# A change to a kernel

A Trainium2 kernel in Tile for eight cores. Each change is traced through the code before it is run; then its result is given, and at the end why.

## The inputs

From the reference program:

~~~python
D_MODEL = 1024
BATCH = 1
SEQ = 1024
DEPTH = 1
D_MIX = D_MODEL
D_ATTN = D_MIX // 2
D_POOL = D_MIX - D_ATTN
N_DIFF_HEADS = 4
DIFF_QK_DIM = D_ATTN // (2 * N_DIFF_HEADS)
DIFF_V_DIM = 2 * DIFF_QK_DIM
POOL_WINDOWS = (2, 4, 8, 16)
N_POOL_GROUPS = len(POOL_WINDOWS)
POOL_GROUP_DIM = D_POOL // N_POOL_GROUPS
D_IN_PROJ = 3 * D_ATTN + D_POOL
N_EXPERTS = 32
TOP_K = 4
D_FF = D_MODEL
SWIGLU_LIMIT = 7.0
SWIGLU_ALPHA = 1.702
Q_BLOCK = 128
MOE_BLOCK = 128
RMS_EPS = 1e-5
kernel_name = "hymba_style_diffattn_pool_moe_block"
_drawn_inputs = setup_float32
def setup_float32(seed: int = 0) -> dict:
    key = jax.random.key(0)
    ks = jax.random.split(key, 24)
    f32 = jnp.float32
    L = DEPTH
    def nrm(k, shape, scale):
        return jax.random.normal(k, shape, f32) * scale
    return {
        "x": nrm(ks[0], (BATCH, SEQ, D_MODEL), 1.0),
        "norm1_g": 1.0 + nrm(ks[1], (L, D_MODEL), 0.02),
        "w_in": nrm(ks[2], (L, D_MODEL, D_IN_PROJ), D_MODEL ** -0.5),
        "lambda_q1": nrm(ks[3], (L, DIFF_QK_DIM), 0.1),
        "lambda_k1": nrm(ks[4], (L, DIFF_QK_DIM), 0.1),
        "lambda_q2": nrm(ks[5], (L, DIFF_QK_DIM), 0.1),
        "lambda_k2": nrm(ks[6], (L, DIFF_QK_DIM), 0.1),
        "subln_g": 1.0 + nrm(ks[7], (L, DIFF_V_DIM), 0.02),
        "w_pool": nrm(ks[8], (L, N_POOL_GROUPS, POOL_GROUP_DIM, POOL_GROUP_DIM), POOL_GROUP_DIM ** -0.5),
        "b_pool": nrm(ks[9], (L, N_POOL_GROUPS, POOL_GROUP_DIM), 0.01),
        "pool_scale": 1.0 + nrm(ks[10], (L, D_POOL), 0.02),
        "w_out": nrm(ks[11], (L, D_MIX, D_MODEL), D_MIX ** -0.5),
        "norm2_g": 1.0 + nrm(ks[12], (L, D_MODEL), 0.02),
        "router_w": nrm(ks[13], (L, D_MODEL, N_EXPERTS), D_MODEL ** -0.5),
        "router_b": nrm(ks[14], (L, N_EXPERTS), 0.01),
        "w_gate": nrm(ks[15], (L, N_EXPERTS, D_MODEL, D_FF), D_MODEL ** -0.5),
        "b_gate": nrm(ks[16], (L, N_EXPERTS, D_FF), 0.01),
        "w_up": nrm(ks[17], (L, N_EXPERTS, D_MODEL, D_FF), D_MODEL ** -0.5),
        "b_up": nrm(ks[18], (L, N_EXPERTS, D_FF), 0.01),
        "w_down": nrm(ks[19], (L, N_EXPERTS, D_FF, D_MODEL), D_FF ** -0.5),
        "b_down": nrm(ks[20], (L, N_EXPERTS, D_MODEL), 0.01),
        "final_g": 1.0 + nrm(ks[21], (D_MODEL,), 0.02),
    }
def setup_float32(seed=0):
    import zlib
    import numpy as np
    out = dict(_drawn_inputs(seed))
    spreads = {}
    factors = {'lambda_q2': 34.365,
     'b_gate': 8.0,
     'b_up': 22.425,
     'b_down': 8.0,
     'final_g': 7.554,
     'b_pool': 2.893}
    for name, (base, spread) in spreads.items():
        noise = np.random.default_rng([zlib.crc32(name.encode()), seed]).standard_normal(out[name].shape)
        drawn = base * np.exp(spread * noise) if base else spread * noise
        out[name] = __import__('jax').numpy.asarray(drawn.astype(out[name].dtype))
    for name, factor in factors.items():
        out[name] = (out[name] * factor).astype(out[name].dtype)
    return out
def setup_inputs():
    return {k: jnp.asarray(v).astype(jnp.bfloat16) for k, v in setup_float32(0).items()}
~~~

## The kernel

This version passes the check below. Parts that the changes do not touch are left out, as marked.

~~~python
import contextlib
import ml_dtypes
import numpy as np
import concourse.bass as bass
from concourse import mybir
from concourse.kernels.custom_comms.operand import get_peer_info
from concourse.libnrt import PhysicalAddress
BF = mybir.dt.bfloat16
F32 = mybir.dt.float32
HF = mybir.dt.float16
I32 = mybir.dt.int32
ALU = mybir.AluOpType
ACTF = mybir.ActivationFunctionType
AX = mybir.AxisListType
GROUPS = [list(range(8))]
ENGS = [mybir.EngineType.PE, mybir.EngineType.DVE, mybir.EngineType.Activation, mybir.EngineType.SP,
        mybir.EngineType.Pool]
CAP = 256
TRASH = 1024
NEG = -1.0e30
def input_shard_spec():
    four = ("core_a", "core_b")
    return {
        "w_pool": (None, four, None, None),
        "b_pool": (None, four, None),
        "pool_scale": (None, four),
    }
C_ME, C_TRI, C_ONE, C_IOTA, C_PB = 0, 128, 256, 384, 640
N_COMMON = C_PB + 8 * 4 * 5
D_MO, D_M, D_OH = 0, 128, 896
D_TIE, D_ID = D_OH + 8, D_OH + 32
N_CORE = D_ID + 18
# ... lines 33 to 63 left out
def kernel(tc, ins, outs):
# ... lines 65 to 70 left out
    hbuf = nc.dram_tensor("hbuf", [1024 + 256, 1024], BF)
    hcopy = nc.dram_tensor("hcopy", [1024, 1024], BF)
    es = contextlib.ExitStack()
    with es:
# ... lines 75 to 79 left out
        def after(inst, first):
            tc.add_manual_dep(inst.ins, first.ins.name,
                              mybir.DependencyInfo(mybir.DependencyClass.Sync, mybir.DependencyReason.DATA),
                              reason="bulk loads stay behind the exchanges")
        rows = pa.tile([128, 128], BF, name="rows")
        nc.vector.memset(rows[:], 0.0)
        nc.sync.dma_start(rows[0:8, :], ins["norm1_g"][0].rearrange("(k p) -> k p", p=128))
        identt = cst.tile([128, 128], BF, name="identt")
        nc.scalar.dma_start(identt[:], t_ident[:, :])
        ident = identt[:]
        identh_ = cst.tile([128, 128], HF, name="identh_")
        nc.vector.tensor_copy(identh_[:], ident)
        identh = identh_[:]
        X = pa.tile([128, 8, 1024], BF, name="X", tag="X")
        W = pa.tile([128, 8, 4, 128], BF, name="W")
# ... lines 95 to 99 left out
        def load_x(e):
            for j in range(4):
                (nc.sync if j % 2 == 0 else nc.scalar).dma_start(X[:, e * 4 + j, :], xv[e, :, j, :])
        def load_wi(f):
            nc.sync.dma_start(W[:, :, f, :], wv[bass.ds(head, 1), :, :, f, :].rearrange("o p k c -> (o p) k c"))
# ... lines 105 to 109 left out
        def row(r, n, src):
            nc.gpsimd.dma_start(rows[r:r + n, :], src)
# ... lines 112 to 115 left out
        brows = pa.tile([128, 2, 128], BF, name="brows")
# ... lines 117 to 120 left out
        core = cst.tile([128, N_CORE], BF, name="core")
        nc.sync.dma_start(core[:], t_core[bass.ds(pid * 128, 128), :])
        common = cst.tile([128, N_COMMON], BF, name="common")
        nc.sync.dma_start(common[:], t_common[:, :])
        ones = common[:, C_ONE:C_ONE + 128]
        lamt = cst.tile([128, 4, 64], BF, name="lamt")
        for n, key in enumerate(("lambda_q1", "lambda_k1", "lambda_q2", "lambda_k2")):
            nc.gpsimd.dma_start(lamt[:, n, :], ins[key][:, :].to_broadcast([128, 64]))
        wpool = cst.tile([128, 128], BF, name="wpool")
        nc.gpsimd.dma_start(wpool[:], ins["w_pool"][0, 0])
        xo = mid.tile([128, 1024], BF, name="xo")
# ... lines 132 to 134 left out
        g2b = mid.tile([128, 1024], BF, name="g2b")
        nc.sync.dma_start(g2b[:], ins["norm2_g"][:, :].to_broadcast([128, 1024]))
        rw = mid.tile([128, 8, 32], BF, name="rw")
        nc.sync.dma_start(rw[:], ins["router_w"][0].rearrange("(k p) e -> p k e", p=128))
        rbb = mid.tile([128, 32], BF, name="rbb")
        nc.sync.dma_start(rbb[:], ins["router_b"][:, :].to_broadcast([128, 32]))
        wout = wp.tile([128, 8, 1024], BF, name="wout", tag="R", bufs=1)
# ... lines 142 to 144 left out
        zero = cst.tile([128, 512], BF, name="zero")
        nc.gpsimd.memset(zero[:], 0.0)
        wts, dyn = {}, {}
        def plan():
            for e in range(4):
# ... lines 150 to 155 left out
                for kind, q in [(kind, q) for q in range(4) for kind in "gu"] + [("d", q) for q in range(4)]:
                    cq = slice(q * 256, q * 256 + 256)
                    if (e, kind) == (1, "d"):
                        whole = whole or wp.tile([128, 8, 1024], BF, name="wd1", tag="R", bufs=1)
                        t = whole[:, :, cq]
                    else:
                        t = wp.tile([128, 8, 256], BF, name=f"w{kind}{e}{q}", tag="w")[:]
# ... lines 163 to 167 left out
        loader = plan()
        def pieces(n, gate=None):
            for _ in range(n):
                d = next(loader, None)
                if d is not None and gate is not None:
                    after(d, gate)
# ... lines 174 to 176 left out
        def big(shape, dt, name):
            return ps.tile(shape, dt, name=name, tag="big", bufs=2)
        def one(shape, dt, name):
            return ps.tile(shape, dt, name=name, tag="one", bufs=3)
        mhalf = cst.tile([128, 8], F32, name="mhalf")
        nc.gpsimd.memset(mhalf[:], -0.5)
        def rsqrt(dst, src, n, inv, scale=1.0):
            t = cst.tile([128, 8], F32, name="rs_t", bufs=3)
            nc.vector.tensor_scalar(t[:, :n], src, inv * scale, 1e-5 * scale, ALU.mult, ALU.add)
            nc.gpsimd.tensor_tensor(dst, t[:, :n], mhalf[:, :n], ALU.pow)
        gp = one([128, 8], BF, "gp")
        nc.tensor.transpose(gp[:], rows[0:8, :], ident[0:8, 0:8])
        g1 = cst.tile([128, 8], F32, name="g1")
        nc.vector.tensor_scalar(g1[:], gp[:], 1 / 16, None, ALU.mult)
        def junk():
            return pa.tile([128, 1024], BF, name="junk", tag="Em", bufs=4)
        ss = pa.tile([128, 8], F32, name="ss")
        rstd = pa.tile([128, 8], F32, name="rstd")
        hT = pa.tile([128, 2, 8, 512], HF, name="hT")
# ... lines 196 to 215 left out
        KVU = pa.tile([128, 8, 384], HF, name="KVU")
        kT = pa.tile([128, 2, 512], HF, name="kT")
        q0 = pa.tile([128, 512], HF, name="q0")
        q1 = pa.tile([128, 512], HF, name="q1")
# ... lines 220 to 245 left out
        rq = pa.tile([128, 4], F32, name="rq")
        nc.vector.tensor_scalar(rq[:], rstd[:, bass.ds(par * 4, 4)], 0.125, None, ALU.mult)
        nrq = pa.tile([128, 4], F32, name="nrq")
        nc.vector.tensor_scalar(nrq[:], rq[:], -1.0, None, ALU.mult)
        lt = cst.tile([128, 2, 64], F32, name="lt")
        nc.gpsimd.tensor_tensor(lt[:, 0], lamt[:, 0], lamt[:, 1], ALU.mult)
        nc.gpsimd.tensor_tensor(lt[:, 1], lamt[:, 2], lamt[:, 3], ALU.mult)
        ls = cst.tile([128, 2], F32, name="ls")
        nc.vector.tensor_reduce(ls[:], lt[:], AX.X, ALU.add)
        le = cst.tile([128, 2], F32, name="le")
        nc.scalar.activation(le[:], ls[:], ACTF.Exp)
        nlam = cst.tile([128, 1], F32, name="nlam")
        nc.vector.scalar_tensor_tensor(nlam[:], le[:, 1:2], -0.2, le[:, 0:1], ALU.add, ALU.subtract)
        SA = pa.tile([128, 8, 64], HF, name="SA")
        SP = pa.tile([128, 8, 64], HF, name="SP")
        so = pa.tile([128, 4], F32, name="so")
        ro = pa.tile([128, 4], F32, name="ro")
        def projvu(e):
            for j2 in range(2):
                vp = one([128, 2, 256], F32, "vp")
                for jj in range(2):
                    j = 2 * j2 + jj
                    n = e * 4 + j
                    for k in range(8):
                        nc.tensor.matmul(vp[:, jj, :], hT[:, e, k, j * 128:(j + 1) * 128], W[:, k, 2:4, :],
                                         start=k == 0, stop=k == 7)
                    nc.scalar.activation(KVU[:, n, 128:384], vp[:, jj, :], ACTF.Copy, scale=rstd[:, n:n + 1])
        st = {}
        O = ps.tile([128, 4, 128], F32, name="O")
        def scores(i):
            n = (i + 1) * 128
            qs = slice(i * 128, n)
            mx = pa.tile([128, 2], F32, name="mx", bufs=3)
            nb = pa.tile([128, 2], F32, name="nb", bufs=3)
            sm = pa.tile([128, 2], F32, name="sm", bufs=4)
            r = pa.tile([128, 2], F32, name="r", bufs=4)
            if i < 2:
                both = big([128, 2, 2, 256], F32, "S")
                Ss = [both[:, 0], both[:, 1]]
            else:
                Ss = [big([128, 2, 512], F32, "S")[:] for _ in range(2)]
            Es = []
            for m, qm in enumerate((q0, q1)):
                S = Ss[m]
                for e, mask in enumerate((common[:, C_ME:C_ME + 128], core[:, D_MO:D_MO + 128])):
                    nc.tensor.matmul(S[:, e, 0:n], qm[:, qs], kT[:, e, 0:n], start=True, stop=False)
                    nc.tensor.matmul(S[:, e, qs], ident, mask, start=False, stop=True)
                if i >= 2:
                    nc.vector.tensor_reduce(mx[:, m:m + 1], S[:, :, 0:n], AX.XY, ALU.max)
                    nc.vector.tensor_scalar(nb[:, m:m + 1], mx[:, m:m + 1], nrq[:, i:i + 1], None, ALU.mult)
            if i < 2:
                nc.vector.tensor_reduce(mx[:], both[:, :, :, 0:n], AX.XY, ALU.max)
                nc.vector.tensor_scalar(nb[:], mx[:], nrq[:, i:i + 1], None, ALU.mult)
            for m in range(2):
                Em = pa.tile([128, 2, 512], HF, name="Em", tag="Em", bufs=4)
                ex_ = nc.scalar.activation(Em[:, :, 0:n], Ss[m][:, :, 0:n], ACTF.Exp, bias=nb[:, m:m + 1],
                                           scale=rq[:, i:i + 1], accum_out=sm[:, m:m + 1])
                Es.append(Em)
            nc.vector.reciprocal(r[:], sm[:])
            rr = pa.tile([128, 1], F32, name="rr", bufs=4)
            nc.vector.scalar_tensor_tensor(rr[:], r[:, 1:2], sm[:, 0:1], nlam[:], ALU.mult, ALU.mult)
            D = pa.tile([128, 128], HF, name="D", bufs=3)
            nc.vector.tensor_scalar(D[:], ident, rr[:], None, ALU.mult)
            st[i] = (Es[0], Es[1], D, r[:, 0:1])
            return ex_
        def av(i):
            n = (i + 1) * 128
            E0, E1, D, r0 = st[i]
            ATs = pa.tile([128, 2, 512], HF, name="ATs", bufs=2)
            for e in range(2):
                AT = one([128, 512], F32, "AT")
                for j in range(i + 1):
                    js = slice(j * 128, (j + 1) * 128)
                    nc.tensor.matmul(AT[:, js], E0[:, e, js], ident, start=True, stop=False)
                    nc.tensor.matmul(AT[:, js], E1[:, e, js], D[:], start=False, stop=True)
                (nc.scalar.copy if e else nc.vector.tensor_copy)(ATs[:, e, 0:n], AT[:, 0:n])
            for e in range(2):
                for j in range(i + 1):
                    nc.tensor.matmul(O[:, i, :], ATs[:, e, j * 128:(j + 1) * 128], KVU[:, e * 4 + j, 128:256],
                                     start=e == 0 and j == 0, stop=e == 1 and j == i)
            nc.scalar.activation(jo[:], O[:, i, :], ACTF.Square, scale=r0, accum_out=so[:, i:i + 1])
        jo = pa.tile([128, 128], BF, name="jo")
        def subln(lo, hi):
            rsqrt(ro[:, lo:hi], so[:, lo:hi], hi - lo, 1 / 128)
            OT = one([128, 4, 128], HF, "OT")
            for i in range(lo, hi):
                On = pa.tile([128, 128], HF, name="On", bufs=3)
                nc.vector.tensor_scalar(On[:], O[:, i, :], ro[:, i:i + 1], st[i][3], ALU.mult, ALU.mult)
                nc.tensor.transpose(OT[:, i, :], On[:], identh)
            return nc.scalar.mul(SA[:, 2 * lo:2 * hi, :], OT[:, lo:hi, :].rearrange("p i (d c) -> p (i d) c", d=2), sg[:])
        def pooling():
            zp = one([128, 4, 128], F32, "zp")
            for i in range(4):
                mm = [(j, c) for j, c in ((i, 4 if i == 0 else 0), (4 + i, 5 if i == 0 else 1))]
                if i:
                    mm += [(i - 1, 2), (3 + i, 3)]
                for t, (j, c) in enumerate(mm):
                    nc.tensor.matmul(zp[:, i, :], KVU[:, j, 256:384], core[:, D_M + c * 128:D_M + (c + 1) * 128],
                                     start=t == 0, stop=t == len(mm) - 1)
            zs = pa.tile([128, 512], HF, name="zs")
            nc.vector.tensor_copy(zs[:], zp[:].rearrange("p a b -> p (a b)"))
            yp = one([128, 512], F32, "yp")
            nc.tensor.matmul(yp[:], wpool[:], zs[:], start=True, stop=True)
            nc.scalar.activation(SP[:], yp[:].rearrange("p (d c) -> p d c", d=8), ACTF.Identity,
                                 bias=pbs[:], scale=psc)
        RB = mid.tile([128, 2, 8, 64], HF, name="RB")
        scores(3)
        projvu(0)
        scores(2)
        projvu(1)
        cp = one([128, 128], BF, "cp")
        nc.tensor.transpose(cp[:], rows[:], ident)
        cols = cst.tile([128, 128], F32, name="cols")
        nc.vector.tensor_copy(cols[:], cp[:])
        bp2 = one([128, 2, 128], BF, "bp2")
        for a in range(2):
            nc.tensor.transpose(bp2[:, a, :], brows[:, a, :], ident)
        cand = cst.tile([128, 2, 128], BF, name="cand")
        nc.scalar.copy(cand[:], bp2[:])
        sg = cst.tile([128, 1], F32, name="sg")
        nc.gpsimd.tensor_scalar_mul(sg[:], cols[:, R_SG:R_SG + 1], 0.8)
        psc = cols[:, R_PS:R_PS + 1]
        pbs = cst.tile([128, 1], F32, name="pbs")
        nc.gpsimd.tensor_tensor(pbs[:], psc, cols[:, R_BP:R_BP + 1], ALU.mult)
        av(3)
        scores(1)
        gate = scores(0)
        av(2)
        pooling()
        pieces(3, gate)
        av(1)
        av(0)
        subln(2, 4)
        sa = subln(0, 2)
        with tc.collective(replica_groups=GROUPS, shared_outs=[RB[:]], sems=2) as cc:
            inc_p = cc.remote_dma_broadcast_einops(RB[:, 1], SP[:], remote_sem=cc.sems[0],
                                                   rearrange="R p S c -> S p R c")
            inc_a = cc.remote_dma_broadcast_einops(RB[:, 0], SA[:], remote_sem=cc.sems[1],
                                                   rearrange="R p S c -> S p R c")
            cc.wait_inc(cc.sems[0], inc_p, acquire=[RB[:, 1]])
            op = big([128, 1024], F32, "op")
            for f in (4, 5, 6, 7):
                for half in range(2):
                    hs = slice(half * 512, half * 512 + 512)
                    c = f % 4
                    nc.tensor.matmul(op[:, hs], RB[:, 1, 2 * c:2 * c + 2, :].rearrange("p r c -> p (r c)"),
                                     wout[:, f, hs], start=f == 4, stop=False)
            cc.wait_inc(cc.sems[1], inc_a, acquire=[RB[:, 0]])
        pieces(5, sa)
        identf = cst.tile([128, 128], F32, name="identf")
        nc.gpsimd.tensor_copy(identf[:], ident)
        rwg = mid.tile([128, 8, 32], F32, name="rwg")
        nc.gpsimd.tensor_tensor(rwg[:], rw[:], cols[:, R_G2:R_G2 + 8].unsqueeze(2).to_broadcast([128, 8, 32]), ALU.mult)
        x1 = mid.tile([128, 1024], F32, name="x1")
        s2 = mid.tile([128, 2], F32, name="s2")
        xx = pa.tile([128, 2, 1024], F32, name="xx", tag="X")
        x1T, xg1 = xx[:, 0].rearrange("p (k c) -> p k c", k=8), xx[:, 1]
        for half in range(2):
            hs = slice(half * 512, half * 512 + 512)
            for c in range(4):
                nc.tensor.matmul(op[:, hs], RB[:, 0, 2 * c:2 * c + 2, :].rearrange("p r c -> p (r c)"),
                                 wout[:, c, hs], start=False, stop=c == 3)
        for half in range(2):
            hs = slice(half * 512, half * 512 + 512)
            nc.vector.tensor_tensor(x1[:, hs], op[:, hs], xo[:, hs], ALU.add)
            nc.scalar.activation(junk()[:, hs], x1[:, hs], ACTF.Square, scale=1 / 32, accum_out=s2[:, half:half + 1])
        t2 = mid.tile([128, 1], F32, name="t2")
        nc.vector.tensor_scalar(t2[:], s2[:, 0:1], s2[:, 1:2], 1e-5, ALU.add, ALU.add)
        r2 = mid.tile([128, 1], F32, name="r2")
# ... lines 415 to 422 left out
        h2 = mid.tile([128, 1024], BF, name="h2")
        nc.vector.tensor_scalar(h2[:, 0:512], xg1[:, 0:512], r2[:], None, ALU.mult)
        nc.scalar.activation(h2[:, 512:1024], xg1[:, 512:1024], ACTF.Copy, scale=r2[:])
        Gall = mid.tile([128, 8, 32], F32, name="Gall")
        with tc.collective(replica_groups=GROUPS, shared_outs=[hbuf[0:1024, :], Gall[:]], sems=2) as cc:
            inc_h = cc.remote_dma_broadcast_einops(hbuf[0:1024, 0:512], h2[:, 0:512], remote_sem=cc.sems[0],
                                                   repeat="R p n -> S (R p) n")
            lp = one([128, 32], F32, "lp")
            for k in range(8):
                nc.tensor.matmul(lp[:], x1T[:, k, :], rwg[:, k, :], start=k == 0, stop=k == 7)
            lg = mid.tile([128, 32], F32, name="lg")
            nc.vector.scalar_tensor_tensor(lg[:], lp[:], r2[:], rbb[:], ALU.mult, ALU.add)
            v8 = mid.tile([128, 8], F32, name="v8")
            nc.vector.max(v8[:], lg[:])
            nv = mid.tile([128, 1], F32, name="nv")
            nc.vector.tensor_scalar(nv[:], v8[:, 0:1], -1.0, None, ALU.mult)
            ex = mid.tile([128, 32], F32, name="ex")
            exi = nc.scalar.activation(ex[:], lg[:], ACTF.Exp, bias=nv[:])
            nc.vector.tensor_copy(v8[:, 4:8], v8[:, 0:1].to_broadcast([128, 4]))
            rest = mid.tile([128, 32], F32, name="rest")
            nc.vector.match_replace(rest[:], v8[:], lg[:], -3.0e38)
            G = mid.tile([128, 32], F32, name="G")
            nc.vector.tensor_tensor(G[:], rest[:], lg[:], ALU.not_equal)
            er = mid.tile([128, 1], F32, name="er")
# ... lines 447 to 449 left out
            with tc.issue_after(exi.ins):
                nc.scalar.activation(nv[:], nv[:], ACTF.Silu)
            inc_g = cc.remote_dma_broadcast_einops(Gall[:], G[:], remote_sem=cc.sems[1],
                                                   repeat="R p e -> S p R e")
            inc_h += cc.remote_dma_broadcast_einops(hbuf[0:1024, 512:1024], h2[:, 512:1024], remote_sem=cc.sems[0],
                                                    repeat="R p n -> S (R p) n")
            cc.wait_inc(cc.sems[1], inc_g, acquire=[Gall[:]])
            cc.wait_inc(cc.sems[0], inc_h, acquire=[hbuf[0:1024, :]])
        ps_cm.__exit__(None, None, None)
        pa_cm.__exit__(None, None, None)
        mo = es.enter_context(tc.sbuf_pool(name="mo", bufs=1))
        pm = es.enter_context(tc.psum_pool(name="pm", bufs=1))
        Gl = mo.tile([128, 8, 4], F32, name="Gl")
        got = nc.vector.tensor_copy(Gl[:, :, 0:2], Gall[:, :, bass.ds(pid * 4, 2)])
        pieces(2, got)
        fgb = mo.tile([128, 1024], BF, name="fgb")
        nc.sync.dma_start(fgb[:], ins["final_g"][:].unsqueeze(0).to_broadcast([128, 1024]))
        bdn = mo.tile([128, 1024], BF, name="bdn")
        nc.gpsimd.memset(bdn[:], 0.0)
        nc.sync.dma_start(bdn[0:32, :], ins["b_down"][0])
        mask = mo.tile([128, 8, 4], BF, name="mask")
        maskall = mo.tile([128, 8, 32], BF, name="maskall")
        R5 = mo.tile([128, 8, 4, 5], BF, name="R5")
        nc.gpsimd.tensor_copy(R5[:].rearrange("p a b c -> p (a b c)"), common[:, C_PB:C_PB + 160])
        posm = mo.tile([128, 4, 8], F32, name="posm")
        left = mo.tile([128, 4], I32, name="left")
        words = mo.tile([128, 2], I32, name="words")
        cts = mo.tile([128, 4], F32, name="cts")
        def tables(lo):
            sl = slice(lo, lo + 2)
            nc.vector.tensor_scalar(mask[:, :, sl], Gl[:, :, sl], 0.0, None, ALU.is_gt)
            pp = pm.tile([128, 8, 2], F32, name="pp", tag="s", bufs=1)
            nc.tensor.matmul(pp[:], common[:, C_TRI:C_TRI + 128], mask[:, :, sl], start=True, stop=False)
            for b in range(7):
                nc.tensor.matmul(pp[:, b + 1:8, :], ones, mask[:, b:b + 1, sl].to_broadcast([128, 7 - b, 2]),
                                 start=False, stop=b == 6)
            nc.vector.tensor_tensor(posm[:, sl, :], pp[:].rearrange("p b s -> p s b"),
                                    mask[:, :, sl].rearrange("p b s -> p s b"), ALU.mult)
            nc.vector.tensor_copy(R5[:, :, sl, 3], Gl[:, :, sl])
            nc.vector.tensor_tensor(R5[:, :, sl, 4], Gl[:, :, sl], R5[:, :, sl, 3], ALU.subtract)
        def width_word(lo, flag):
            wf = mo.tile([128, 2], F32, name="wf", bufs=2)
            nc.vector.tensor_scalar(wf[:], cts[:, lo:lo + 2], 32.0, float(CAP), ALU.max, ALU.min)
            wd = mo.tile([128, 1], F32, name="wd", bufs=2)
            nc.vector.scalar_tensor_tensor(wd[:], wf[:, 1:2], 256.0, wf[:, 0:1], ALU.mult, ALU.add)
            if flag is None:
                nc.vector.tensor_scalar(words[:, lo // 2:lo // 2 + 1], wd[:], -257.0, None, ALU.add)
            else:
                nc.vector.scalar_tensor_tensor(words[:, lo // 2:lo // 2 + 1], wd[:], -257.0, flag, ALU.add, ALU.add)
        tables(0)
        iota = common[:, C_IOTA:C_IOTA + CAP]
        toff = mo.tile([128, 2], F32, name="toff")
        nc.gpsimd.iota(toff[:], [[128, 2]], base=TRASH, channel_multiplier=1, allow_small_or_imprecise_dtypes=True)
        idxs, gsl, xgs = {}, {}, {}
        def select(pos, r5, src, split):
            Sel = mo.tile([128, 8, CAP], BF, name="Sel", bufs=2)
            lp2 = pm.tile([128, 2, 5], F32, name="lp2", tag="s", bufs=1)
            ls2 = mo.tile([128, 2, 5], F32, name="ls2", bufs=5)
            ig = mo.tile([128, 2], I32, name="ig", bufs=5)
            xg = []
            for ts in ((0,), (1,)) if split else ((0, 1),):
                lo, hi = ts[0], ts[-1] + 1
# ... lines 512 to 520 left out
                for t in ts:
                    g = mo.tile([128, 1024], BF, name="xg", bufs=8)
                    last = nc.gpsimd.indirect_dma_start(
                        g[:], None, src[:, :], bass.IndirectOffsetOnAxis(ap=ig[:, t:t + 1], axis=0))
                    xg.append(g)
            tv = mo.tile([128, 2], F32, name="tv", bufs=5)
            nc.vector.tensor_scalar(tv[:], ls2[:, :, 2], -1.0, 1.0, ALU.mult, ALU.add)
            isx = mo.tile([128, 2], I32, name="isx", bufs=5)
            nc.vector.tensor_tensor(tv[:], tv[:], toff[:], ALU.mult)
            dv = nc.vector.tensor_tensor(isx[:], tv[:], ig[:], ALU.add)
            gs = mo.tile([128, 2], F32, name="gs", bufs=5)
            nc.vector.tensor_tensor(gs[:], ls2[:, :, 3], ls2[:, :, 4], ALU.add)
            nc.vector.tensor_scalar(gs[:], gs[:], 1 / 1.702, None, ALU.mult)
            return xg, isx, gs, last, pe, dv
        def lists(e):
            xgs[e], idxs[e], gsl[e], last, pe, dv = select(posm[:, e, :], R5[:, :, e, :], hbuf, e == 0)
            return last, pe, dv
        def xpose(xg):
            xT = mo.tile([128, 8, CAP], BF, name="xT", bufs=2)
            for t in range(2):
                tp = pm.tile([128, 8, 128], BF, name="tpx", tag="tp", bufs=2)
                for k in range(8):
                    mm = nc.tensor.transpose(tp[:, k, :], xg[t][:, k * 128:(k + 1) * 128], ident)
                nc.scalar.copy(xT[:, 0:4, t * 128:(t + 1) * 128], tp[:, 0:4])
                ev = nc.vector.tensor_copy(xT[:, 4:8, t * 128:(t + 1) * 128], tp[:, 4:8])
            return xT, mm, ev
        work = []
        for w in range(3):
            work.append([mo.tile([128, CAP], BF, name=f"work{w}{c}") for c in "gsu"])
            for t in work[-1]:
                nc.gpsimd.memset(t[:], 0.0)
        yTs = [mo.tile([128, 8, CAP], BF, name=f"yTs{w}") for w in range(2)]
        for t in yTs:
            nc.gpsimd.memset(t[:], 0.0)
        last, pe, dv = lists(0)
        pieces(4, last)
        shapes = []
        def widths(n):
            engs = (nc.tensor, nc.vector, nc.scalar)
            word = nc.values_load(words[0:1, n:n + 1], engines=ENGS if n == 0 else ENGS[:3], min_val=0, max_val=(1 << 17) - 1)
            for i in range(2):
                shapes.append([eng.shape_register(2 * n + i) for eng in engs])
            for j, eng in enumerate(engs):
                eng.move_shape([shapes[2 * n][j], shapes[2 * n + 1][j]], [[(1, (word & 255) + 1)], [(1, ((word >> 8) & 255) + 1)]])
            return word
        nc.vector.tensor_scalar(maskall[:], Gall[:], 0.0, None, ALU.is_gt)
        ct = pm.tile([128, 32], F32, name="ct", tag="y", bufs=2)
        for b in range(8):
            nc.tensor.matmul(ct[:], ones, maskall[:, b, :], start=b == 0, stop=b == 7)
        cnt = mo.tile([128, 8, 4], F32, name="cnt")
        ctc = nc.vector.tensor_copy(cnt[:].rearrange("p c s -> p (c s)"), ct[:])
        own = core[:, D_OH:D_OH + 8]
        oh8 = mo.tile([128, 2, 8], F32, name="oh8")
# ... lines 574 to 576 left out
        flag = mo.tile([128, 1], F32, name="flag")
        nc.vector.tensor_reduce(flag[:], cnt[:].rearrange("p c s -> p (c s)"), AX.X, ALU.max)
        nc.vector.tensor_scalar(flag[:], flag[:], float(CAP), 65536.0, ALU.is_gt, ALU.mult)
        width_word(0, flag[:])
        wm = pm.tile([128, 512], F32, name="wm", tag="gu", bufs=3)
        with tc.issue_after(pe.ins):
            for n in range(8):
                nc.tensor.matmul(wm[:], ident, common[:, 0:512], start=n == 0, stop=n == 7)
        pieces(26 - 9 - 3 - 5 - 2 - 4, last)
        xT, mm, ev = xpose(xgs[0])
        with tc.issue_after(mm.ins):
            word0 = widths(0)
        last, pe, dv = lists(1)
        V = nc.vector
        bgs = mo.tile([128, 2, 4, 8], F32, name="bgs")
        own_b = cols[:, R_BG:R_BG + 32].rearrange("p (a s f) -> p a s f", a=2, s=2)
        nc.gpsimd.tensor_copy(bgs[:, 0, 0:2, :], own_b[:, 0])
        nc.gpsimd.tensor_scalar_add(bgs[:, 1, 0:2, :], own_b[:, 1], 1.0)
        def hidden(aT, f, wg, wu, xT, b_g, b_u, sr):
            gu = pm.tile([128, 2, CAP], F32, name="gu", tag="gu", bufs=3)
            for a, wt in enumerate((wg, wu)):
                for k in range(8):
                    nc.tensor.matmul(gu[:, a, :].shape_from_register(sr[0]), wt[:, k, :],
                                     xT[:, k, :].shape_from_register(sr[0]), start=k == 0, stop=k == 7)
            gm, sl, um = work[f % 3]
            nc.vector.tensor_scalar(gm[:].shape_from_register(sr[1]), gu[:, 0, :].shape_from_register(sr[1]),
                                    b_g, 7.0, ALU.add, ALU.min)
            nc.scalar.activation(sl[:].shape_from_register(sr[2]), gm[:].shape_from_register(sr[2]), ACTF.Silu,
                                 scale=1.702)
            nc.vector.tensor_scalar(um[:].shape_from_register(sr[1]), gu[:, 1, :].shape_from_register(sr[1]),
                                    b_u, 8.0, ALU.add, ALU.min)
            nc.vector.scalar_tensor_tensor(aT[:, f, :], um[:], -6.0, sl[:], ALU.max, ALU.mult)
        def down(yT, d, wd, aT, sr):
            yp = pm.tile([128, CAP], F32, name="yp", tag="y", bufs=2)
            for f in range(8):
                nc.tensor.matmul(yp[:].shape_from_register(sr[0]), wd[:, f, :],
                                 aT[:, f, :].shape_from_register(sr[0]), start=f == 0, stop=f == 7)
            if d % 2:
                nc.vector.tensor_scalar(yT[:, d, :].shape_from_register(sr[1]), yp[:].shape_from_register(sr[1]),
                                        1.0, None, ALU.mult)
            else:
                nc.scalar.activation(yT[:, d, :].shape_from_register(sr[2]), yp[:].shape_from_register(sr[2]),
                                     ACTF.Copy)
        def put(yT, lo, hi, t, gs, rowv, ix):
            tp = pm.tile([128, hi - lo, 128], BF, name="tpy", tag="tp", bufs=2)
            for d in range(lo, hi):
                nc.tensor.transpose(tp[:, d - lo, :], yT[:, d, t * 128:(t + 1) * 128], ident)
            yb = mo.tile([128, (hi - lo) * 128], BF, name="yb", tag="yb", bufs=4)
            nc.vector.tensor_scalar(yb[:], tp[:].rearrange("p a b -> p (a b)"), gs[:, t:t + 1], None, ALU.mult)
            return nc.gpsimd.indirect_dma_start(
                rowv, bass.IndirectOffsetOnAxis(ap=ix[:, t:t + 1], axis=0), yb[:], None, compute_op=ALU.add)
        def overflow():
            def tiles(n, shape):
                return [wp.tile(shape, BF, name="ov", tag="w") for _ in range(n)]
            H, A, wg, wu = [tiles(4, [128, 8, 256]) for _ in range(4)]
            Sel, xTo, aTo = [tiles(2, [128, 4, 512]) for _ in range(3)]
            with tc.If(word0 > 65535, preferred_fallthrough_block=False):
                with tc.collective(replica_groups=GROUPS, shared_outs=[hcopy[:, :]], sems=1) as cc:
                    inc = cc.remote_dma_broadcast_einops(hcopy[:, :], h2[:], remote_sem=cc.sems[0],
                                                         repeat="R p n -> S (R p) n")
                    cc.wait_inc(cc.sems[0], inc, acquire=[hcopy[:, :]])
                for q in range(4):
                    nc.sync.dma_start(H[q][:], hcopy[:, q * 256:q * 256 + 256].rearrange("(b p) n -> p b n", p=128))
                for q in range(4):
                    V.memset(A[q][:], 0.0)
                for slot in range(4):
                    rem = nc.values_load(left[0:1, slot:slot + 1], engines=ENGS[:4], min_val=0, max_val=768)
                    with tc.If(rem > 0, preferred_fallthrough_block=False):
                        ex = nc.sync.value_load(eid[0:1, slot:slot + 1], min_val=0, max_val=31)
                        def load(key, t):
                            src = ins[key][0].rearrange("e (k p) n -> e p k n", p=128)
                            for q in range(4):
                                nc.sync.dma_start(t[q][:], src[bass.ds(ex, 1), :, :, q * 256:q * 256 + 256]
                                                  .rearrange("o p k n -> (o p) k n"))
                        more(slot, 256, 128, H, A, wg, wu, Sel, xTo, aTo, load)
                        with tc.If(rem > 128, preferred_fallthrough_block=False):
                            more(slot, 384, 512, H, A, wg, wu, Sel, xTo, aTo, load)
                        with tc.If(rem > 640, preferred_fallthrough_block=False):
                            more(slot, 896, 128, H, A, wg, wu, Sel, xTo, aTo, load)
                with tc.collective(replica_groups=GROUPS, shared_outs=[t[:] for t in H], sems=1) as cc:
                    inc = 0
                    for q in range(4):
                        inc += cc.remote_dma_broadcast_einops(H[q][:], A[q][:], remote_sem=cc.sems[0],
                                                              rearrange="R p S c -> S p R c")
                    cc.wait_inc(cc.sems[0], inc, acquire=[t[:] for t in H])
                for q in range(4):
                    for r in range(8):
                        qs = slice(q * 256, q * 256 + 256)
                        V.tensor_tensor(x1[:, qs], x1[:, qs], H[q][:, r, :], ALU.add)
        def more(slot, first, n, H, A, wg, wu, Sel, xTo, aTo, load):
            def bank():
                return pm.tile([128, 512], F32, name="ob", tag="gu", bufs=3)
            load("w_gate", wg)
            load("w_up", wu)
            pos = mo.tile([128, 8], F32, name="pos", bufs=2)
            V.tensor_scalar(pos[:], posm[:, slot, :], float(-first), None, ALU.add)
            gsc = mo.tile([128, 8], F32, name="gsc", bufs=2)
            V.tensor_scalar(gsc[:], Gl[:, :, slot], 1 / 1.702, None, ALU.mult)
            for b in range(8):
                for lo in range(0, n, CAP):
                    w = min(CAP, n - lo)
                    if lo:
                        V.tensor_scalar(pos[:, b:b + 1], pos[:, b:b + 1], float(-CAP), None, ALU.add)
                    V.tensor_scalar(Sel[b // 4][:, b % 4, lo:lo + w], iota[:, 0:w], pos[:, b:b + 1], None, ALU.is_equal)
            for d in range(8):
# ... lines 682 to 685 left out
                V.tensor_copy(xTo[d // 4][:, d % 4, 0:n], xp[:, 0:n])
            for f in range(8):
                fs = slice(f % 2 * 128, f % 2 * 128 + 128)
                gp_, up_ = bank(), bank()
                for ps_, wt in ((gp_, wg), (up_, wu)):
                    for k in range(8):
                        nc.tensor.matmul(ps_[:, 0:n], wt[f // 2][:, k, fs], xTo[k // 4][:, k % 4, 0:n], start=k == 0, stop=k == 7)
                t1 = mo.tile([128, 1024], BF, name="t1", tag="xg", bufs=8)
                t2_ = mo.tile([128, 1024], BF, name="t2_", tag="xg", bufs=8)
                gm, sl, um = t1[:, 0:n], t1[:, 512:512 + n], t2_[:, 0:n]
                V.tensor_scalar(gm, gp_[:, 0:n], bgs[:, 0, slot, f:f + 1], 7.0, ALU.add, ALU.min)
                nc.scalar.activation(sl, gm, ACTF.Silu, scale=1.702)
                V.tensor_scalar(um, up_[:, 0:n], bgs[:, 1, slot, f:f + 1], 8.0, ALU.add, ALU.min)
                V.scalar_tensor_tensor(aTo[f // 4][:, f % 4, 0:n], um, -6.0, sl, ALU.max, ALU.mult)
            load("w_down", wg)
            for t in range(n // 128):
                tp = pm.tile([128, 8, 128], BF, name="tps", tag="tp", bufs=2)
                for b in range(8):
                    nc.tensor.transpose(tp[:, b, :], Sel[b // 4][:, b % 4, t * 128:t * 128 + 128], ident)
                V.tensor_copy(xTo[t // 2][:, t % 2 * 2:t % 2 * 2 + 2, :].rearrange("p a c -> p (a c)"),
                              tp[:].rearrange("p a b -> p (a b)"))
            Y = [t[:].rearrange("p a c -> p (a c)").rearrange("p (t n) -> p t n", t=2) for t in Sel]
# ... lines 708 to 724 left out
        def assign():
            tie = core[:, D_TIE:D_TIE + 16]
            Dk = mo.tile([128, 16], F32, name="Dk")
            V.tensor_tensor(Dk[:].rearrange("p (c s) -> p c s", s=2), cnt[:, :, 2:4],
                            tie.rearrange("p (c s) -> p c s", s=2), ALU.add)
            cmpd = mo.tile([128, 16, 16], F32, name="cmpd")
            V.tensor_tensor(cmpd[:], Dk[:].unsqueeze(1).to_broadcast([128, 16, 16]),
                            Dk[:].unsqueeze(2).to_broadcast([128, 16, 16]), ALU.is_gt)
            rD = mo.tile([128, 16], F32, name="rD")
            V.tensor_reduce(rD[:], cmpd[:], AX.X, ALU.add)
            L = mo.tile([128, 8], F32, name="L")
            V.tensor_tensor(L[:], cnt[:, :, 0], cnt[:, :, 1], ALU.add)
            V.tensor_tensor(L[:], L[:], core[:, D_TIE + 16:D_TIE + 24], ALU.add)
            cmpl = mo.tile([128, 8, 8], F32, name="cmpl")
            rL = mo.tile([128, 8], F32, name="rL")
            ro8 = mo.tile([128, 8], F32, name="ro8")
            r_own = mo.tile([128, 2], F32, name="r_own")
            oh = mo.tile([128, 2, 16], F32, name="oh")
            for n in range(2):
# ... lines 744 to 749 left out
                if n == 0:
                    pick = mo.tile([128, 8, 16], F32, name="pick")
# ... lines 752 to 754 left out
                    pl = mo.tile([128, 8], F32, name="pl")
                    V.tensor_reduce(pl[:], pick[:], AX.X, ALU.add)
                    V.tensor_tensor(L[:], L[:], pl[:], ALU.add)
            eo = mo.tile([128, 2, 16], F32, name="eo")
            eid = mo.tile([128, 4], I32, name="eid")
            V.tensor_tensor(eo[:], oh[:], core[:, D_ID:D_ID + 16].unsqueeze(1).to_broadcast([128, 2, 16]), ALU.mult)
            eidf = mo.tile([128, 2], F32, name="eidf")
            V.tensor_reduce(eidf[:], eo[:], AX.X, ALU.add)
            V.tensor_copy(eid[:, 2:4], eidf[:])
            gsel = mo.tile([128, 8, 16], F32, name="gsel", bufs=2)
# ... lines 765 to 770 left out
            ce = mo.tile([128, 2, 16], F32, name="ce")
# ... lines 772 to 777 left out
            V.tensor_copy(eid[:, 0:2], core[:, D_ID + 16:D_ID + 18])
            V.tensor_scalar(cts[:], cts[:], float(-CAP), 0.0, ALU.add, ALU.max)
            V.tensor_copy(left[:], cts[:])
            for n in range(2):
                dyn[n] = nc.sync.value_load(eid[0:1, 2 + n:3 + n], min_val=0, max_val=31)
            bsel = mo.tile([128, 2, 8, 16], F32, name="bsel")
            for n in range(2):
                nc.gpsimd.tensor_tensor(bsel[:], cand[:].rearrange("p a (j f) -> p a f j", f=8),
                                        oh[:, n:n + 1, :].unsqueeze(1).to_broadcast([128, 2, 8, 16]), ALU.mult)
                V.tensor_reduce(bgs[:, :, 2 + n, :], bsel[:], AX.X, ALU.add)
            V.tensor_scalar(bgs[:, 1, 2:4], bgs[:, 1, 2:4], 1.0, None, ALU.add)
            return eid
        scat = {}
        idx2 = []
        for e in range(4):
            sr = shapes[e]
            aT = mo.tile([128, 8, CAP], BF, name="aT", bufs=2)
            for f in range(8):
                fs = slice(f % 2 * 128, f % 2 * 128 + 128)
                if (e, f) == (0, 2):
# ... lines 798 to 800 left out
                if (e, f) == (0, 6):
                    last, _, _ = lists(3)
                    for part in range(2):
                        t2_ = mo.tile([128, 2], I32, name=f"idx2{part}")
                        V.tensor_scalar(t2_[:], idxs[3][:], 2, part, ALU.mult, ALU.add)
                        idx2.append(t2_)
                if (e, f) == (1, 4):
                    widths(1)
                hidden(aT, f, wts[e, "g", f // 2][:, :, fs], wts[e, "u", f // 2][:, :, fs], xT,
                       bgs[:, 0, e, f:f + 1], bgs[:, 1, e, f:f + 1], sr)
                if f % 2:
                    pieces(0 if (e, f) < (0, 5) else 10 if (e, f) == (0, 5) else 2, last if (e, f) == (0, 5) else None)
            nxt = xpose(xgs[e + 1])[0] if e < 3 else None
            yT = yTs[e % 2]
            parts = 2 if e == 3 else 1
            for part in range(parts):
                nd = 8 // parts
                for d in range(part * nd, part * nd + nd):
                    down(yT, d, wts[e, "d", d // 2][:, :, d % 2 * 128:d % 2 * 128 + 128], aT, sr)
                    if d % 2 and e != 1:
                        pieces(1)
                for t in range(2):
                    rowv = hbuf[:, :] if parts == 1 else hbuf[:, :].rearrange("r (h c) -> (r h) c", h=2)
                    sc = put(yT, part * nd, part * nd + nd, t, gsl[e], rowv, idxs[e] if parts == 1 else idx2[part])
                    scat.setdefault((e, part), []).append(sc)
                    if t:
                        tc.declare_no_dep(sc.ins, prev.ins, query=mybir.DependencyQuery.ANY, reason="disjoint rows")
# ... lines 828 to 831 left out
            if e == 0:
                Gb = mid.tile([128, 128], BF, name="Gb")
                nc.gpsimd.memset(Gb[:], 0.0)
                nc.gpsimd.tensor_copy(Gb[:, 0:32], G[:])
                gT = pm.tile([128, 128], BF, name="gT", tag="tp", bufs=2)
                nc.tensor.transpose(gT[:], Gb[:], ident)
                gTs = mid.tile([128, 128], BF, name="gTs")
                nc.scalar.copy(gTs[:], gT[:])
                for half in range(2):
                    hs = slice(half * 512, half * 512 + 512)
                    bp = pm.tile([128, 512], F32, name="bp", tag="y", bufs=2)
# ... lines 843 to 846 left out
        RY = wp.tile([128, 8, 1024], BF, name="RY", tag="R", bufs=1)
        with tc.collective(replica_groups=GROUPS, shared_outs=[RY[:]], sems=2) as cc:
            incs = []
            with tc.issue_after(scat[3, 1][1].ins):
                mark = nc.gpsimd.memset(flag[:], 0.0)
            for h in range(2):
                with tc.issue_after(mark.ins):
                    incs.append(cc.remote_dma_broadcast_einops(
                        RY[:, :, h * 512:h * 512 + 512], hbuf[0:1024, h * 512:h * 512 + 512],
                        remote_sem=cc.sems[h], rearrange="R (S p) n -> S p R n"))
                if h == 0:
                    send = nc.cur_bb.bb.instructions[-1]
                    for o in scat[3, 1]:
                        tc.declare_no_dep(send, o.ins, query=mybir.DependencyQuery.ANY, reason="disjoint columns")
            for h in range(2):
                cc.wait_inc(cc.sems[h], incs[h], acquire=[RY[:, :, h * 512:h * 512 + 512]])
        overflow()
        m8 = lamt[:, 0:2].rearrange("p a c -> p (a c)")
        nc.gpsimd.tensor_scalar(m8, ident, -8.0, None, ALU.mult)
        xh = mo.tile([128, 1024], BF, name="xh", tag="xg", bufs=8)
        xl = mo.tile([128, 1024], BF, name="xl", tag="xg", bufs=8)
        ob = mo.tile([128, 1024], BF, name="ob", tag="xg", bufs=8)
        XF = wp.tile([128, 1024], F32, name="XF", tag="w")
        OA = [wp.tile([128, 8, 256], BF, name=f"OA{c}", tag="w") for c in range(4)]
        s3 = fin.tile([128, 4], F32, name="s3")
# ... lines 872 to 874 left out
        for c in range(4):
            cs = slice(c * 256, c * 256 + 256)
            sp = pm.tile([128, 256], F32, name="sp", tag="y" if c < 2 else "gu", bufs=2 if c < 2 else 3)
            sps.append(sp)
            nc.tensor.matmul(sp[:], ident, xh[:, cs], start=True, stop=False)
            nc.tensor.matmul(sp[:], ident, xl[:, cs], start=False, stop=False)
# ... lines 881 to 888 left out
        t3 = fin.tile([128, 2], F32, name="t3")
        r3 = fin.tile([128, 1], F32, name="r3")
# ... lines 891 to 900 left out
        with tc.collective(replica_groups=GROUPS, shared_outs=[o[:] for o in OA], sems=4) as cc:
            for arm in tc.SwitchCoreId([mybir.EngineType.Pool, mybir.EngineType.SP], n=128):
# ... lines 903 to 907 left out
                if rank == 0:
                    cc.wait_entry_barrier(synchronizes=[o[:] for o in OA])
                    for h in range(2):
                        nc.sync.dma_start(ov[h][:, 0, :], ob[h * 64:h * 64 + 64, :])
                for c in range(4):
                    cs = slice(c * 256, c * 256 + 256)
                    if rank == 0:
                        cc.wait_inc(cc.sems[c], sum(p.peer_dma_mask.bit_count() for p in peers), acquire=[OA[c][:]])
                        for h in range(2):
                            nc.sync.dma_start(ov[h][:, 1:8, cs], OA[c][h * 64:h * 64 + 64, 1:8, :])
# ... lines 918 to 922 left out
~~~

## The check

Each version is built for the chip and then run in the instruction-level simulator with its race detector on. The run must end, and the outputs must be finite and agree with the reference within bounds. A version can fail by a data race, a semaphore race, a deadlock, NaN or inf, wrong values, a read of memory that it has not written, or a refusal by the build. The simulator fills memory that was never written with NaN and refuses most reads of bytes that still belong to an earlier tile. Tile gives a tile its slot at its first write; tiles of one tag take their slots in the order in which the code first writes them, while other ready work may be reordered; a deadlock over slots is found when the kernel is built.

## Change 1, to the kernel above

~~~diff
--- before.py
+++ after.py
@@ -367,21 +367,16 @@
         psc = cols[:, R_PS:R_PS + 1]
         pbs = cst.tile([128, 1], F32, name="pbs")
         nc.gpsimd.tensor_tensor(pbs[:], psc, cols[:, R_BP:R_BP + 1], ALU.mult)
-        av(3)
-        scores(1)
-        gate = scores(0)
-        av(2)
-        pooling()
-        pieces(3, gate)
-        av(1)
-        av(0)
-        subln(2, 4)
-        sa = subln(0, 2)
         with tc.collective(replica_groups=GROUPS, shared_outs=[RB[:]], sems=2) as cc:
+            pooling()
             inc_p = cc.remote_dma_broadcast_einops(RB[:, 1], SP[:], remote_sem=cc.sems[0],
                                                    rearrange="R p S c -> S p R c")
-            inc_a = cc.remote_dma_broadcast_einops(RB[:, 0], SA[:], remote_sem=cc.sems[1],
-                                                   rearrange="R p S c -> S p R c")
+            av(3)
+            scores(1)
+            gate = scores(0)
+            av(2)
+            pieces(3, gate)
+            av(1)
             cc.wait_inc(cc.sems[0], inc_p, acquire=[RB[:, 1]])
             op = big([128, 1024], F32, "op")
             for f in (4, 5, 6, 7):
@@ -390,6 +385,11 @@
                     c = f % 4
                     nc.tensor.matmul(op[:, hs], RB[:, 1, 2 * c:2 * c + 2, :].rearrange("p r c -> p (r c)"),
                                      wout[:, f, hs], start=f == 4, stop=False)
+            av(0)
+            subln(2, 4)
+            sa = subln(0, 2)
+            inc_a = cc.remote_dma_broadcast_einops(RB[:, 0], SA[:], remote_sem=cc.sems[1],
+                                                   rearrange="R p S c -> S p R c")
             cc.wait_inc(cc.sems[1], inc_a, acquire=[RB[:, 0]])
         pieces(5, sa)
         identf = cst.tile([128, 128], F32, name="identf")
@@ -545,10 +545,12 @@
                 ev = nc.vector.tensor_copy(xT[:, 4:8, t * 128:(t + 1) * 128], tp[:, 4:8])
             return xT, mm, ev
         work = []
-        for w in range(3):
-            work.append([mo.tile([128, CAP], BF, name=f"work{w}{c}") for c in "gsu"])
-            for t in work[-1]:
+        for w in range(2):
+            work.append([mo.tile([128, CAP], F32 if c == "g" else BF, name=f"work{w}{c}") for c in "gsu"])
+            for t in work[-1][1:]:
                 nc.gpsimd.memset(t[:], 0.0)
+        b7 = mo.tile([128, 1], F32, name="b7")
+        nc.gpsimd.memset(b7[:], 7 * 1.702)
         yTs = [mo.tile([128, 8, CAP], BF, name=f"yTs{w}") for w in range(2)]
         for t in yTs:
             nc.gpsimd.memset(t[:], 0.0)
@@ -590,7 +592,7 @@
         V = nc.vector
         bgs = mo.tile([128, 2, 4, 8], F32, name="bgs")
         own_b = cols[:, R_BG:R_BG + 32].rearrange("p (a s f) -> p a s f", a=2, s=2)
-        nc.gpsimd.tensor_copy(bgs[:, 0, 0:2, :], own_b[:, 0])
+        nc.gpsimd.tensor_scalar(bgs[:, 0, 0:2, :], own_b[:, 0], -1.0, 7.0, ALU.mult, ALU.add)
         nc.gpsimd.tensor_scalar_add(bgs[:, 1, 0:2, :], own_b[:, 1], 1.0)
         def hidden(aT, f, wg, wu, xT, b_g, b_u, sr):
             gu = pm.tile([128, 2, CAP], F32, name="gu", tag="gu", bufs=3)
@@ -598,11 +600,11 @@
                 for k in range(8):
                     nc.tensor.matmul(gu[:, a, :].shape_from_register(sr[0]), wt[:, k, :],
                                      xT[:, k, :].shape_from_register(sr[0]), start=k == 0, stop=k == 7)
-            gm, sl, um = work[f % 3]
-            nc.vector.tensor_scalar(gm[:].shape_from_register(sr[1]), gu[:, 0, :].shape_from_register(sr[1]),
-                                    b_g, 7.0, ALU.add, ALU.min)
+            gm, sl, um = work[f % 2]
+            nc.scalar.activation(gm[:].shape_from_register(sr[2]), gu[:, 0, :].shape_from_register(sr[2]), ACTF.Relu,
+                                 scale=-1.0, bias=b_g)
             nc.scalar.activation(sl[:].shape_from_register(sr[2]), gm[:].shape_from_register(sr[2]), ACTF.Silu,
-                                 scale=1.702)
+                                 scale=-1.702, bias=b7[:])
             nc.vector.tensor_scalar(um[:].shape_from_register(sr[1]), gu[:, 1, :].shape_from_register(sr[1]),
                                     b_u, 8.0, ALU.add, ALU.min)
             nc.vector.scalar_tensor_tensor(aT[:, f, :], um[:], -6.0, sl[:], ALU.max, ALU.mult)
@@ -692,9 +694,10 @@
                         nc.tensor.matmul(ps_[:, 0:n], wt[f // 2][:, k, fs], xTo[k // 4][:, k % 4, 0:n], start=k == 0, stop=k == 7)
                 t1 = mo.tile([128, 1024], BF, name="t1", tag="xg", bufs=8)
                 t2_ = mo.tile([128, 1024], BF, name="t2_", tag="xg", bufs=8)
-                gm, sl, um = t1[:, 0:n], t1[:, 512:512 + n], t2_[:, 0:n]
-                V.tensor_scalar(gm, gp_[:, 0:n], bgs[:, 0, slot, f:f + 1], 7.0, ALU.add, ALU.min)
-                nc.scalar.activation(sl, gm, ACTF.Silu, scale=1.702)
+                t3_ = mo.tile([128, 512], F32, name="t3_", tag="xg", bufs=8)
+                gm, sl, um = t3_[:, 0:n], t1[:, 512:512 + n], t2_[:, 0:n]
+                nc.scalar.activation(gm, gp_[:, 0:n], ACTF.Relu, scale=-1.0, bias=bgs[:, 0, slot, f:f + 1])
+                nc.scalar.activation(sl, gm, ACTF.Silu, scale=-1.702, bias=b7[:])
                 V.tensor_scalar(um, up_[:, 0:n], bgs[:, 1, slot, f:f + 1], 8.0, ALU.add, ALU.min)
                 V.scalar_tensor_tensor(aTo[f // 4][:, f % 4, 0:n], um, -6.0, sl, ALU.max, ALU.mult)
             load("w_down", wg)
@@ -785,6 +788,7 @@
                 nc.gpsimd.tensor_tensor(bsel[:], cand[:].rearrange("p a (j f) -> p a f j", f=8),
                                         oh[:, n:n + 1, :].unsqueeze(1).to_broadcast([128, 2, 8, 16]), ALU.mult)
                 V.tensor_reduce(bgs[:, :, 2 + n, :], bsel[:], AX.X, ALU.add)
+            V.tensor_scalar(bgs[:, 0, 2:4], bgs[:, 0, 2:4], -1.0, 7.0, ALU.mult, ALU.add)
             V.tensor_scalar(bgs[:, 1, 2:4], bgs[:, 1, 2:4], 1.0, None, ALU.add)
             return eid
         scat = {}
~~~

### Trace

1. Hunks in order.
 - Attention: the RB collective now opens before `pooling()`. The SP broadcast goes first; av(3), scores(1), scores(0), av(2), `pieces(3, gate)` and av(1) follow. Then come the sems[0] wait, eight `op` matmuls, av(0), both sublns, the SA broadcast and the sems[1] wait. PSUM tags `big` and `one` and tile O are touched, with SBUF tag `Em`.
 - `work`: two sets instead of three, `gm` becomes F32 without a memset, and `b7` [128,1] F32 is new.
 - `bgs[:, 0, 0:2]` becomes 7 minus the bias.
 - `hidden`: clamp by Relu on ScalarE, Silu with scale -1.702 and bias `b7`.
 - `more`: the same, with `t3_` [128,512] F32 on tag `xg`.
 - `assign`: `bgs[:, 0, 2:4]` becomes 7 minus the bias.

2. Are pooling's operands written at its new place? It reads `KVU[:, j, 256:384]` for j 0..7, `core`, `wpool`, `pbs` and `psc`. `projvu(0)` writes KVU rows 0..3 and `projvu(1)` rows 4..7, both above the collective. `pbs` is written on the line just above, and `psc` views `cols`, copied from `cp`. Everything has its writer first.

3. PSUM space. `one` has three banks. The order is cp, bp2, zp, yp, then two AT per av, then OT twice. zp is released by the `zs` copy, yp by the Identity activation, and each AT by its copy into ATs; none is held across a later request. `big` has two slots of 4 KiB: scores(3) takes two, scores(2) two, scores(1) one, scores(0) one, then `op`. Every scores call still precedes `op`, so the slot that `op` needs comes from a scores tile whose Exp is already written in the code. `op` stays live through av(0) and subln, which ask only for `one`. 4 + 3 + 1 banks for O gives 8, unchanged.

4. Can `Em` with four slots lock? scores(3) and scores(2) fill four. av(3) releases two, scores(1) takes them, and scores(0) needs the pair that av(2) reads. In the code av(2) follows scores(0), as it did before. Does av(2) need anything from scores(0)? It reads E0, E1 and D of `st[2]`, `ident` and KVU, so its AT matmuls can run on PE. The ScalarE copy of AT e=1 may sit behind the waiting Exp, but both AT tiles fit in three `one` slots, so all E reads finish without that copy. No cycle. D has three buffers: scores(0) takes the fourth D after av(3) has read the first. `r` has four buffers for four live values.

5. Does O survive the split? In av(0) the group `O[:, 0, :]` opens with `start=e == 0 and j == 0`, clearing the bits of O's bank. The Trainium skill's PSUM page says that a first matmul clears bits over its 2 KiB bank and leaves data outside its output alone. Groups 3, 2 and 1 ended with stop before that, so their sums are data only. subln then reads O[:, 2:4] and O[:, 0:2].

6. `op` accumulates across the interruption: f=4 starts each half in its own bank, f=5..7 add, and later c=0..3 add with start=False. The matmuls of av(0) and the transposes of subln write O and `one` banks, never `op`'s banks. The bits of `op` therefore remain set for its second part.

7. Cross-core waiting. Each core sends SP, waits on `cc.sems[0]` for inc_p, then later sends SA and waits on `cc.sems[1]` for inc_a. Can all eight block? The SP send depends on pooling, which depends on projvu, all before either of these `cc.sems` waits. Thus sems[0] reaches inc_p on every core. After it, av(0), subln and the SA send need only local work, so sems[1] also fills. Each semaphore has one stream and one wait, so an early SA from a fast peer cannot satisfy the SP wait. It lands in `RB[:, 0]`, which no matmul reads until after `acquire=[RB[:, 0]]`; the matmuls inside the collective read `RB[:, 1]`.

8. `rsqrt` in subln uses Pool for the pow. If the sems[0] wait holds Pool, the pow comes later and SP is already sent; no circle. `pieces(3, gate)` adds a dependence on the scores(0) Exp, which does not depend on those loads. plan's body is partly left out; the printed lines show only wp tiles. `gate` and `sa` are assigned before use.

9. `gm` lost its memset. Is any byte read unwritten? Relu writes `gm[:].shape_from_register(sr[2])` and Silu reads `gm` with the same sr[2] on the same engine, so the widths are identical, from 1 to 256 columns. The full-width reader `scalar_tensor_tensor(aT[:, f, :], um[:], -6.0, sl[:]...)` touches only um and sl, and `for t in work[-1][1:]` zeroes exactly those. With `work[f % 2]`, f=0, 2, 4, 6 share set 0; f=2's Relu overwriting f=0's `gm` is ordered by Tile after f=0's Silu. Correct reuse, only tighter.

10. Arithmetic: Relu(-g + (7 - b)) = max(7 - (g + b), 0) = r. Silu(-1.702 r + 11.914) = Silu(1.702 min(g + b, 7)). For g+b = 2, r = 5 and 11.914 - 8.51 = 3.404 = 1.702 × 2. For g+b = 9, r = 0 gives 11.914. F32 `gm` keeps the subtraction from costing bf16 digits.

11. Who supplies 7 - b for each slot? Slots 0 and 1 come from Pool's `tensor_scalar(..., -1.0, 7.0, ALU.mult, ALU.add)` on SBUF `cols`, legal for that engine. Slots 2 and 3 come from the `bsel` reduce over n=0 and n=1, then one in-place transform after the loop, so neither is converted twice. The lines around the assign call are left out; the printed readers in hidden and more both expect the new form.

12. PSUM conflict: `gu` is [128,2,256] F32 = 2048 bytes, one bank. ScalarE now reads half 0 while VectorE reads half 1 for `um`. The PSUM page says that two engines on one bank and quadrant collide even when both read. Does anything order them? Both accesses name the same Tile tensor, and Tile serializes any same-bank pair of two engines within a tensor. In xpose, ScalarE and VectorE likewise evacuate two halves of `tp`. The suspicion closes on Tile's bank tracking.

13. Space and operands: the work sets go from 9 × 512 = 4608 bytes to 2 × (1024 + 512 + 512) = 4096, and `b7` adds one small tile. `t3_` is 512 × 4 = 2048 bytes, equal to the `xg` slot. Three of eight slots are live per f in more, and the gathers were consumed by xpose before. ScalarE may read PSUM with a [128,1] pointer bias; `b7` is memset before lists(0), ahead of every Silu that reads it.

14. Weighing: no fault followed to a failure. The riskiest new access is ScalarE's Relu on `gu[:, 0, :]` beside VectorE's `um` read, closed by the ordering Tile gives to accesses of one bank through the single tile `gu = pm.tile([128, 2, CAP], F32, ...)`. Next is the split collective, closed by the separate `cc.sems[0]` and `cc.sems[1]`. The forecast is that the version passes; what remains open is the left-out body of plan and assign.

Verdict before the run: it passes the check (chance of passing: 82 in 100).

### Result

The version passed the check.

## Why change 1 passed

A near version read memory that it had not written, or went out of bounds:

~~~text
concourse.bass_interp.WorkerFailure: Worker process crashed during simulation: 1 (exit code 1), 2 (exit code 1), 3 (exit code 1), 4 (exit code 1), 5 (exit code 1), 6 (exit code 1), 7 (exit code 1), 8 (exit code 1)
Worker 1 raised RuntimeError: Attempt to read data for sbuf tensor work0u_898 (id: 148) accessed memory that's potentially conflicting with
- xx_783 (line 401, id: 119)
(The other workers' errors are in this exception's `raised`, and on stderr.)
~~~

From that version to this one:

~~~diff
--- before.py
+++ after.py
@@ -548,4 +548,6 @@
         for w in range(2):
             work.append([mo.tile([128, CAP], F32 if c == "g" else BF, name=f"work{w}{c}") for c in "gsu"])
+            for t in work[-1][1:]:
+                nc.gpsimd.memset(t[:], 0.0)
         b7 = mo.tile([128, 1], F32, name="b7")
         nc.gpsimd.memset(b7[:], 7 * 1.702)
~~~

The riskiest spot is a full-width read behind register-width writes. In `hidden`, `um` and `sl` are written through `shape_from_register`, so only as many columns as the expert's token count, clamped to 32 to 256 by `width_word`, are filled. Then `nc.vector.scalar_tensor_tensor(aT[:, f, :], um[:], -6.0, sl[:], ALU.max, ALU.mult)` reads all 256 columns of both. The line that keeps this right is `for t in work[-1][1:]: nc.gpsimd.memset(t[:], 0.0)`, which writes every column of the "s" and "u" tiles before the first read.

The near version is this one without those two lines. Its message names `work0u_898`, the `um` tile of set 0, and says the read touched memory potentially conflicting with `xx_783`. The pool `pa` that held `xx` was closed before `mo` opened, and the unwritten tail of `work0u` still belonged to `xx`. The deciding rule, from the statement of the check and the message, is that most reads of bytes that still belong to an earlier tile are refused until the new tile writes them.

The "g" tile may go without a memset. Its writer, Relu, and its only reader, Silu, both use `sr[2]`, so the reader sees exactly the columns just written.

The new Relu and Silu operands, `b7` and the converted `bgs`, have printed writers; for slots 2 and 3 of `bgs` the writer is in `assign`, whose call is among the left-out lines.

On a chip. No chip run of this version is shown, and a pass in the simulator leaves that open.

The trace in hindsight. The forecast was right. Step 9 decided it: it named the full-width reader, the two tiles it touches and the memset that zeroes them, which is the line the near version lacks. Step 14 nevertheless ranked the `gu` bank pair as riskiest.

Step 7 says "waits on `cc.sems[0]` for inc_p, then later sends SA", and step 8 says "If the sems[0] wait holds Pool". By default `cc.wait_inc` executes nothing and holds no engine; later accesses of `RB[:, 1]` wait. Their conclusions stand. Step 9's "from 1 to 256 columns" is also wrong at the low end: `width_word` raises every count to at least 32, which leaves the step's argument unchanged.

The build settles the doubts over the slots of `big` and `Em`; the simulator pass settles that over the interrupted `op` for the checker only. The order around `plan` and the `assign` call rested on left-out lines.

To carry over. When a change drops or narrows a memset on work tiles filled through `shape_from_register`, compare each reader's width with the writer's: a full-width VectorE reader, like this `scalar_tensor_tensor`, needs the whole tile written first, while a reader on the same register does not.
